# A change to a kernel

A Trainium2 kernel in raw Bass. Each change is traced through the code before it is run; then its result is given, and at the end why.

## The inputs

From the reference program:

~~~python
D_MODEL = 1024
BATCH = 1
SEQ = 256
DEPTH = 1
CTX_LEN = 256
GRID_W = 64
N_HEADS = 8
HEAD_DIM = 64
D_ATTN = N_HEADS * 2 * HEAD_DIM
D_HYENA = D_MODEL
SHORT_CONV = 3
FILTER_EMB = 33
FILTER_ORDER = 64
DECAY_TARGET = 1e-2
FAST_DECAY_PCT = 0.3
SLOW_DECAY_PCT = 1.5
D_FF = 2816
ROPE_THETA = 10000.0
Q_BLOCK = 128
N_MOD = 9
N_PROJ = 3 * D_HYENA + 3 * D_ATTN + 2 * D_MODEL
SPLITS = (3 * D_HYENA, 3 * D_HYENA + D_ATTN, 3 * D_HYENA + 2 * D_ATTN, 3 * D_HYENA + 3 * D_ATTN)
EPS = 1e-6
RWKV_HEAD = 64
RWKV_HEADS = 8
RWKV_DIM = RWKV_HEADS * RWKV_HEAD
W_LORA = 64
A_LORA = 64
G_LORA = 128
DECAY_SCALE = math.exp(-0.5)
LNX_EPS = 64e-5
ATT_HEADS = 8
ATT_KV_HEADS = 2
ATT_HEAD = 64
ATT_DIM = ATT_HEADS * ATT_HEAD
KV_DIM = ATT_KV_HEADS * ATT_HEAD
WINDOW = 128
BLOCK = 128
NEG_INF = -1e30
N_EXPERTS = 16
CAPACITY_FACTOR = 2
EXPERT_FF = 1024
NORM_EPS = 1e-6
RWKV_COLS = 3 * RWKV_DIM + G_LORA + 2 * W_LORA + 2 * A_LORA
_drawn_inputs = setup_inputs
def setup_inputs(seed=0):
    out = dict(first_inputs(seed))
    for name, value in second_inputs(seed + 1).items():
        if name != "x":
            out[name + "_2"] = value
    return out
def setup_inputs(seed=0):
    import zlib
    import numpy as np
    out = dict(_drawn_inputs(seed))
    spreads = {}
    factors = {'norm_g': 3.218,
     'hy_conv_b': 47.46,
     'filt_b1': 5.152,
     'filt_b2': 4.894,
     'filt_b3': 3.166,
     'filt_freq': 8.0,
     'lambda_q1': 5.025,
     'lambda_k1': 7.134,
     'subln_g': 92.349,
     'w_up_f_2': 3.54,
     'w_up_b_2': 3.886,
     'k_k_2': 200.0,
     'ln_x_b_2': 7.825,
     'attn_sink_2': 14.864,
     'a_up_f_2': 2.703,
     'a_up_b_2': 2.935,
     'k_a_2': 3.783,
     'ln_x_w_2': 2.955}
    for name, (base, spread) in spreads.items():
        noise = np.random.default_rng([zlib.crc32(name.encode()), seed]).standard_normal(out[name].shape)
        drawn = base * np.exp(spread * noise) if base else spread * noise
        out[name] = jnp.asarray(drawn.astype(out[name].dtype))
    for name, factor in factors.items():
        out[name] = (out[name] * factor).astype(out[name].dtype)
    return out
~~~

## The kernel

This version passes the check below. Parts that the changes do not touch are left out, as marked.

~~~python
import math
import numpy as np
import concourse.bass as bass
from concourse import mybir
from contextlib import ExitStack
P = 128
D = 1024
T = 256
KD = D // P
D_FF = 2816
FT = D_FF // P
N_MOD = 9
HEADS = 8
N_EXP = 16
CAP = 2 * T // N_EXP
FFT = 2 * T
SLAB = 16 * P
RING = 4
N_HEAD_MODS = 2
ADA_TILES = (N_MOD - N_HEAD_MODS) * KD
ADA_RING = 4
ADA_TURN = 4
IN_TURNS = 5
ADA_IN = IN_TURNS * ADA_TURN
# ... lines 25 to 30 stand in the diff
EX_STEPS = 42
GROUP = 4
N_GROUPS = N_EXP // GROUP
H = P // 2
# ... lines 35 to 42 left out
COLS = [("b_ada", 72), ("g", 48), ("cw0", 24), ("cw1", 24), ("cw2", 24), ("cb", 24), ("hyb", 8), ("subg", 1),
        ("fb", 3), ("ffreq", 1), ("lam", 4), ("nmix", 8), ("mup", 15), ("mun", 15), ("w0", 8), ("a0", 8),
        ("kk", 4), ("ka", 4), ("rk", 4), ("lnw", 4), ("lnb", 4), ("nffn", 8), ("nfin", 8), ("sink", 8)]
COL0 = {}
_at = 0
for _n, _c in COLS:
# ... lines 49 to 55 stand in the diff
_at = 0
for _name, _count in DENSE:
    SLAB0[_name] = _at
    _at += _count
# ... lines 60 to 67 stand in the diff
          ("ffn2_in", {0: 1, 1: 1, 2: 1, 3: 1, 5: 1, 6: 1}), ("ffn2_seven", {0: 10, 1: 10, 2: 9, 3: 9}), ("ffn2_out", _rot(16)),
          ("shift", {0: 4, 1: 3, 2: 3, 3: 3, 5: 1, 6: 1}), ("kkn", {5: 1, 6: 1}), ("lora", {7: 3, 5: 3, 6: 2}),
          ("aq", {b: 1 for b in (7, 5, 6, 0, 1, 2)}), ("toks", {5: 3, 6: 3})]
# ... lines 71 to 74 left out
STAGES += [("gn", {0: 1, 1: 1, 2: 1, 3: 1, 5: 2, 6: 2}), ("batt", {0: 4, 1: 4, 5: 4, 6: 4, 7: 4}),
           ("gates2", _rot(12, (2, 3))), ("proja", _rot(8)), ("projr", _rot(8)), ("wout", _rot(16)),
           ("route", {7: 1, 0: 1, 1: 1, 2: 1}), ("htok", {5: 2, 6: 2}), ("gather0", {1: 1, 5: 1, 0: 1}),
           ("moe", {1: 2 * N_GROUPS + 2, 2: 3 * N_GROUPS + 2, 5: 3 * N_GROUPS, 6: 3 * N_GROUPS}), ("resid", {3: 1, 7: 1, 0: 1})]
FILLS = {}
_n = [0] * 8
for _name, _uses in STAGES:
    FILLS[_name] = list(_n)
# ... lines 83 to 87 left out
def pair_count(at, a, b=0):
    i, q_ = at
    return a * q_ + b if i is None else i * (4 * a) + (a * (2 + q_) + b)
def set_count(at, a, b=0):
# ... lines 92 to 94 left out
EARLY_PAIRS = len(EARLY) // 2
# ... lines 96 to 99 left out
def nth(at, a=1, b=0):
# ... lines 101 to 105 left out
def gate2_at(t):
    return (f"tail{t // 2}", 7, t % 2) if t < 4 else ("gates2", 2 + t % 2, t // 2 - 2)
AQ_BANKS = (7, 5, 6, 0, 1, 2)
# ... lines 109 to 114 stand in the diff
    f32 = np.float32
    out = {}
    t = np.linspace(0.0, 1.0, T, dtype=f32)[:, None]
# ... lines 118 to 124 left out
    tt = np.arange(T)[:, None].astype(np.float64)
# ... lines 126 to 156 left out
    for half in range(2):
# ... lines 158 to 197 left out
def lay_out(inp):
# ... lines 199 to 207 left out
    w2 = g["w_in_2"][0]
# ... lines 209 to 226 left out
    gate, up, down = (np.stack([k_pairs(w) for w in g[n][0]]).reshape(N_GROUPS, GROUP, KD // 2, P, SLAB).swapaxes(1, 2)
# ... lines 228 to 238 left out
    tokens = np.concatenate([xT, cT], axis=2).transpose(1, 0, 2).reshape(P, KD * 2 * T)
# ... lines 240 to 258 left out
    w1 = np.concatenate([g["filt_w1"][0], np.zeros((64 - 33, 64), np.float32)], axis=0)
# ... lines 260 to 272 left out
def build(nc, dram, out_dram):
# ... lines 274 to 277 left out
    mult, add, sub, mx_op, mn_op = ALU.mult, ALU.add, ALU.subtract, ALU.max, ALU.min
    ds = bass.ds
    ctx = ExitStack()
    with ctx:
# ... lines 282 to 287 left out
        arena = sb("arena", [P, N_PAGES * PAGE])
        def page(at, words, a=None):
            lo = int(at * PAGE)
            v = arena[:, lo:lo + words]
            return v if a is None else v.rearrange("p (n a) -> p n a", a=a)
        ring = [page(i, SLAB, P) for i in range(RING)]
        ring_wide = [page(i, SLAB, 256) for i in range(RING)]
# ... lines 295 to 309 left out
        sq = sb("sq", [P, 2 * 512])
        ex_late = [[page(5, D), page(5.5, D)], [page(6, D), page(6.5, D)], [page(4.5, D), sil[:, :]],
                   [page(8, D), page(8.5, D)], [page(10.5, D), sq[:, :]], [page(7, D), page(7.5, D)]]
        sd = sb("sd", [P, 512])
        rstd = sb("rstd", [P, 512])
# ... lines 315 to 319 left out
        fh = sb("fh", [P, 4 * T])
# ... lines 321 to 342 left out
        X = page(4, 4096, 512)
        h1 = page(6, 4096, 512)
        hid1 = page(8, FT * 512, 512)
        y1 = page(14, 4096, 512)
        in_t1 = fh[:, :].rearrange("p (k n) -> p k n", n=T)
        in_t2 = [t_[:, :].rearrange("p (k n) -> p k n", n=T) for t_ in (sd, rstd)]
        in_t4 = page(13.5, 1024, T)
# ... lines 350 to 355 stand in the diff
        Falt = page(19.75, 2 * P, P)
        decay = page(13, 2048, 1024)
        w4 = page(22, 2048)
# ... lines 359 to 362 left out
        rope = page(19.5, 512, 256)
# ... lines 364 to 370 left out
        q_sb = page(22, 2048, 256)
        kT = page(20, 4096, 512)
        vtok = page(14, 4096, 1024)
        gates = page(12, 4096, 256)
# ... lines 375 to 398 left out
        US = page(8, 15 * 256, 256)
# ... lines 400 to 466 left out
        rt = sil[:, 512:1024]
        over, slot = fh[0:N_EXP, 0:2 * T], fh[0:N_EXP, 2 * T:4 * T]
        raw_v = raw[:, :].rearrange("p (s n) -> p s n", n=256)
        ps = [ctx.enter_context(nc.psum_tensor(f"bank{i}", [P, 512], fp32)) for i in range(8)]
        slab_loaded = [sem(f"slab_loaded{i}") for i in range(RING)]
        slab_started = sem("slab_started")
# ... lines 473 to 477 left out
        full = [sem(f"full{i}") for i in range(8)]
        evac = [sem(f"evac{i}") for i in range(8)]
# ... lines 480 to 504 left out
        ws_ready = sem("ws_ready")
        ws_used = sem("ws_used")
        ht_ready = sem("ht_ready")
        in_copied = sem("in_copied")
        in_base = sem("in_base")
# ... lines 510 to 522 left out
        h_ready = sem("h_ready")
# ... lines 524 to 545 left out
        turned = sem("turned")
# ... lines 547 to 575 left out
        x_moved = sem("x_moved")
        fin_scaled = sem("fin_scaled")
        fin_diag = sem("fin_diag")
# ... lines 579 to 585 stand in the diff
            return xsum_ready, xsum_used, X_SUMS[r]
        def square_slot(r, j, n):
            if n > T:
                return sq[:, j % 2 * n:j % 2 * n + n]
            o = (0 if r in OUT_SUMS else 2 * T) + j % 2 * T
            return sq[:, o:o + n]
        def sum_slot(r, n):
            if n > T:
                return rstd[:, 0:n]
            return (sd if r in OUT_SUMS else rstd)[:, T:T + n]
        RESID = (3, 4, 7, 0)
        def take(pe, stage, b, k):
            v = FILLS[stage][b] + k
            if not (isinstance(v, int) and v == 0):
                pe.wait_ge(evac[b], v)
        def got(eng, stage, b, k):
            eng.wait_ge(full[b], FILLS[stage][b] + k + 1)
        def evacuated(eng, stage, b, k):
            eng.wait_ge(evac[b], FILLS[stage][b] + k + 1)
# ... lines 605 to 607 left out
            def do(self, ins):
                self.n += 1
                ins.then_inc(self.s, 1)
            def settle(self):
                self.eng.wait_ge(self.s, self.n)
        class Stream:
# ... lines 614 to 616 left out
            def block(self):
                first = self.at == 0
                if first:
                    s = self.slab % self.n
                    self.eng.wait_ge(self.loaded[s], 16 * (self.slab // self.n + 1) + self.turn)
                blk_ap = self.slots[self.slab % self.n][:, self.at, :]
                self.at = (self.at + 1) % 16
                if self.at == 0:
                    self.slab += 1
                return blk_ap, first
            def whole(self, slots):
                assert self.at == 0
                s = self.slab % self.n
                self.eng.wait_ge(self.loaded[s], 16 * (self.slab // self.n + 1) + self.turn)
                self.slab += 1
                return slots[s]
            def loop(self, i, per):
                assert self.at == 0 and per % self.n == 0
                self.turn = i * (16 * per // self.n)
# ... lines 636 to 641 stand in the diff
        def _(sp):
            sp.dma_start(cond[:, :], dram["cond"]).then_inc(cols_in, 16)
            sp.dma_start(col_sb[:, :], dram["cols"]).then_inc(cols_in, 16)
# ... lines 645 to 650 left out
            for j in range(RING):
                sp.dma_start(ring_flat[j], dram["dense"][j]).then_inc(slab_loaded[j], 16)
            first_mixed = (N_DENSE - 20) // RING
            with sp.Fori(1, first_mixed) as i:
                for j in range(RING):
                    sp.wait_ge(slab_started, i * RING + (j - RING + 2))
                    sp.dma_start(ring_flat[j], dram["dense"][ds(i * RING + j, 1), :, :].rearrange("s p n -> (s p) n"))\
                        .then_inc(slab_loaded[j], 16)
# ... lines 659 to 665 left out
            for m in range(first_mixed * RING, N_DENSE):
                sp.wait_ge(slab_started, m - RING + 2)
                sp.dma_start(ring_flat[m % RING], dram["dense"][m]).then_inc(slab_loaded[m % RING], 16)
# ... lines 669 to 691 left out
            for m in range(N_DENSE - RING, N_DENSE):
                if m < N_DENSE - 1:
                    sp.wait_ge(slab_started, m + 2)
# ... lines 695 to 729 left out
        def _(pool):
# ... lines 731 to 733 left out
            nc.gpsimd.memset(fh[:, 0:T], 0.0).then_inc(zeros_set, 1)
# ... lines 735 to 747 left out
            w = ring[0]
            pool.wait_ge(slab_loaded[0], 16)
            nc.gpsimd.tensor_tensor(in_s1[0], w[:, 8:12, :], w[:, 12:16, :], add).then_inc(ws_ready, 1)
            pool.wait_ge(ws_ready, 1)
            nc.gpsimd.tensor_tensor(in_s2[0], in_s1[0], w[:, 0:4, :], sub).then_inc(ws_ready, 1)
            nc.gpsimd.tensor_tensor(w[:, 8:12, :], w[:, 0:4, :], w[:, 8:12, :], sub).then_inc(ws_ready, 1)
            pool.wait_ge(ws_ready, 2)
# ... lines 755 to 760 stand in the diff
            nc.gpsimd.tensor_tensor(t1, h1[:, 0:4, second], h1[:, 0:4, first], sub).then_inc(tt_ready, 1)
            nc.gpsimd.tensor_tensor(t3, h1[:, 4:8, second], h1[:, 0:4, second], sub).then_inc(tt_ready, 1)
            pool.wait_ge(tt_ready, 1)
            nc.gpsimd.tensor_tensor(t2, h1[:, 4:8, second], t1, sub).then_inc(tt_ready, 1)
            pool.wait_ge(tt_ready, 3)
            nc.gpsimd.tensor_tensor(t4, h1[:, 4:8, first], t2, sub).then_inc(tt_ready, 1)
# ... lines 767 to 825 left out
        def _(pe):
            mm = nc.tensor.matmul
            st = Stream(pe, slab_loaded, slab_started, ring, RING)
            def product(out, k_tiles, rhs, last_sem=None, norm=None, arrived=None):
                for k in range(k_tiles):
                    if norm is not None:
                        pe.wait_ge(h_ready, KD * norm + k + 1)
                    if arrived is not None:
                        arrived(k)
                    w, first = st.block()
                    ins = mm(out, lhsT=w, rhs=rhs(k), start=k == 0, stop=k == k_tiles - 1)
                    if first:
                        ins.then_inc(slab_started, 1)
                if last_sem is not None:
                    ins.then_inc(last_sem, 1)
# ... lines 841 to 859 left out
            def ada_sums(stage, k, kp):
# ... lines 861 to 863 left out
                slab = head_flat[4 * k + kp]
# ... lines 865 to 944 left out
            def in_plain(at, started=True):
                slot = st.slab % RING
                w, a = ring[slot], SETS[at[1] % 2][0]
                pe.wait_ge(slab_loaded[slot], 16 * (st.slab // RING + 1) + st.turn)
# ... lines 949 to 951 left out
                if head:
                    pe.wait_ge(h_ready, 4)
                part(a, 0, lambda k: w[:, k, :], lambda k: h1[:, k, 0:T], slab_started if started else None)
                if head:
                    pe.wait_ge(h_ready, 8)
                part(a, T, lambda k: w[:, 4 + k, :], lambda k: h1[:, 4 + k, 0:T]).then_inc(full[a], 1)
                return w
            def in_summed(at, w, started=False, last=None):
                s, (_, b, c_, d) = at[1] % 2, SETS[at[1] % 2]
                pe.wait_ge(ht_ready, 6)
                pe.wait_ge(ws_ready, pair_count(at, 4, 2))
# ... lines 963 to 965 left out
                pe.wait_ge(ws_ready, pair_count(at, 4, 4))
                take(pe, "ffn1_in", c_, set_count(at, 1))
                part(c_, 0, lambda k: in_s4[s][:, k, :], lambda k: h1[:, 4 + k, T:2 * T])
                part(c_, T, lambda k: w[:, 8 + k, :], lambda k: h1[:, k, T:2 * T]).then_inc(full[c_], 1)
# ... lines 970 to 975 left out
            def ffn1_in():
# ... lines 977 to 990 left out
            def seven_products(stage, use, step, s, tokens, tok, sums, toks_made):
                (a, b), (s1, s2, s4) = TWO_SETS[s], sums
                slot = st.slab % RING
                w = ring[slot]
                pe.wait_ge(slab_loaded[slot], 16 * (st.slab // RING + 1) + st.turn)
# ... lines 996 to 1035 left out
            def last_hidden(made):
                def arrived(k):
                    if k == 0:
                        pe.wait_ge(made, FT - 2)
                    elif k >= FT - 2:
                        pe.wait_ge(made, k + 1)
                return arrived
            ffn1_in()
            for t in range(2 * KD):
                take(pe, "ffn1_out", t % 4, t // 4)
                product(ps[t % 4][:, 0:T], FT, lambda k: x_then_ctx(t, k), full[t % 4],
# ... lines 1047 to 1049 left out
            tiles("z", 24, KD, lambda k: h1[:, k, 0:T], T, norm=1, after=ctx_norms)
            def gated_to_tokens(n):
                kt, half = n // 2, n % 2
                take(pe, "ut", 5 + half, n // 2)
                for q_ in range(4):
# ... lines 1055 to 1084 stand in the diff
                j, half = i // 2, i % 2
                for im in range(2):
                    b = 2 * half + im
                    take(pe, "uspec", b, j)
                    for kt in range(2):
# ... lines 1090 to 1096 stand in the diff
                for f in range(4):
                    ins = mm(ps[ct % 4][:, 0:T], lhsT=Y[:, f, ct * P:ct * P + P], rhs=Finv[:, f, :],
                             start=f == 0, stop=f == 3)
                ins.then_inc(full[ct % 4], 1)
            assert st.at == 0
            for n in range(GATE_PAIRS):
                gate_pair(n)
            def scores(hd):
                for qb in range(2):
                    for m in range(2):
                        b = 2 * m + qb
                        take(pe, "att", b, hd)
                        mm(ps[b][:, :], lhsT=q_sb[64 * m:64 * m + 64, hd, qb * P:qb * P + P],
                           rhs=kT[64 * m:64 * m + 64, hd, :], start=True, stop=True).then_inc(full[b], 1)
            def hyena_out(ks):
                for k in ks:
                    w, first = st.block()
                    ins = mm(ps[4][:, 0:T], lhsT=w, rhs=hy[:, k, :], start=k == 0, stop=k == KD - 1)
                    if first:
                        ins.then_inc(slab_started, 1)
                return ins
            def late_gate(b, lo, hi):
                for k in range(lo, hi):
                    w, first = st.block()
                    ins = mm(ps[b][:, 0:T], lhsT=w, rhs=h1[:, k, 0:T], start=k == 0, stop=k == KD - 1)
                    if first:
                        ins.then_inc(slab_started, 1)
# ... lines 1124 to 1133 stand in the diff
            late_gate(7, 0, 4)
            hyena_out(range(HY_EARLY, 5))
            for hd in range(HEADS):
                if hd + 1 < HEADS:
                    scores(hd + 1)
# ... lines 1139 to 1145 stand in the diff
                    take(pe, "att", 5 + qb, hd)
                    for kt in range(4):
                        ins = nc.tensor.transpose(ps[5 + qb][:, kt * P:kt * P + P],
                                                  prob[:, 4 * (hd % 2) + qb, kt * P:kt * P + P], ident)
                    ins.then_inc(full[5 + qb], 1)
                hyena_out(range(5, KD)).then_inc(full[4], 1)
                evacuated(pe, "att", 5, hd)
                evacuated(pe, "att", 6, hd)
                take(pe, "att", 7, hd)
                for kt in range(4):
# ... lines 1156 to 1190 left out
            def second_hidden(k):
                if k == 0:
                    pe.wait_ge(sv_hid, SEVENS - 2)
                elif k >= FT - 2:
                    pe.wait_ge(sv_hid, SEVENS - FT + k + 1)
            def half_tiles(stage, norm, after):
                held = []
                for half in range(2):
                    for t, b in enumerate(EARLY):
# ... lines 1200 to 1202 left out
                        for k in range(KD):
                            if t == 0:
                                pe.wait_ge(h_ready, KD * (norm + half) + k + 1)
# ... lines 1206 to 1209 left out
                            if first and half == (t > 0):
                                ins.then_inc(slab_started, 1)
# ... lines 1212 to 1245 left out
            def lora_up(n):
                which, d, half = n // 4, n // 2 % 2, n % 2
                b, use = lora_at(n)
# ... lines 1249 to 1255 left out
            for t in range(len(EARLY), 15):
                b, use = shift_at(t)
# ... lines 1258 to 1286 left out
            for tt in range(2):
                for k in range(KD):
                    ins = mm(ps[AQ_BANKS[5]][:, tt * P:tt * P + P], lhsT=h[:, k, tt * P:tt * P + P], rhs=bl[k][0],
                             start=k == 0, stop=k == KD - 1)
                    if tt == 0 and bl[k][1]:
                        ins.then_inc(slab_started, 1)
# ... lines 1293 to 1295 left out
            def gate2(t, lo=0, hi=KD):
                stage, b, use = gate2_at(t)
                if lo == 0:
                    take(pe, stage, b, use)
                for k in range(lo, hi):
                    w, first = st.block()
                    ins = mm(ps[b][:, 0:T], lhsT=w, rhs=h[:, k, :], start=k == 0, stop=k == KD - 1)
                    if first:
                        ins.then_inc(slab_started, 1)
# ... lines 1305 to 1644 left out
            def group_product(banks, kp, lhs, i, step):
                slab = step_slabs(i, step)
# ... lines 1647 to 1742 left out
        def _(act):
# ... lines 1744 to 1748 left out
            act.dma_start(arena[:, 4 * PAGE:6 * PAGE], dram["tokens"]).then_inc(tokens_in, 16)
# ... lines 1750 to 1758 left out
            def root(r, n):
                act.wait_ge(full[4], norm_fill(r) + 1)
                A(sd[:, 0:n], ps[4][:, 0:n], ACT.Sqrt, bias=eps[:, 0:1], scale=1.0 / D).then_inc(evac[4], 1)
# ... lines 1762 to 1788 left out
            act.dma_start(page(19.5, 512), dram["rope"]).then_inc(spectra_in, 16)
# ... lines 1790 to 1793 left out
            def seven_copy(at):
# ... lines 1795 to 1797 left out
                A(sv_p1[s][:, 0, :], ps[a][:, 0:P], ACT.Copy).then_inc(sv_copied, 1)
# ... lines 1799 to 1802 left out
            def in_copy(at):
# ... lines 1804 to 1807 left out
                A(in_up[s][:, 0, :], ps[a][:, 0:T], ACT.Copy).then_inc(in_copied, 1)
# ... lines 1809 to 1818 left out
            def leave(stage, r, y, t, at=0, w=T):
# ... lines 1820 to 1822 left out
                A(y[:, t, at:at + w], ps[n % 4][:, 0:w], ACT.Copy).then_inc(evac[n % 4], 1)
# ... lines 1824 to 1857 left out
            for n in range(24):
                got(act, "z", n % 4, n // 4)
                A((x0, u, zv)[n // 8][:, n % 8, :], ps[n % 4][:, 0:T], ACT.Identity, bias=c("cb", n),
                  scale=c("cw1", n)).then_inc(z_scaled, 1)
                if n == 0:
                    root(3, T)
                elif 4 <= n < 4 + KD:
                    act.wait_ge(x_ready, KD + n - 3)
# ... lines 1866 to 1882 stand in the diff
                A(yc[:, ct, :], ps[ct % 4][:, 0:T], ACT.Copy, scale=tiny[:, 8 + ct:9 + ct]).then_inc(evac[ct % 4], 1)
            act.dma_start(page(19, HEADS * P)[0:HEADS], dram["headbc"]).then_inc(headbc_in, 16)
            def gate_pair_out(n):
                evacuated(act, "gates", TWO_SETS[n % 2][1], n // 2)
                A(gates[:, 2 * n:2 * n + 2, :], sil_v[:, n % 2, :].rearrange("p (a n) -> p a n", n=T), ACT.Sigmoid)\
                    .then_inc(gate_done, 1)
            for n in range(GATE_PAIRS):
                a = TWO_SETS[n % 2][0]
                got(act, "gates", a, n // 2)
                if n > 1:
                    act.wait_ge(sv_base, n - 1)
                A(gate_p1[n % 2][:, 0, :], ps[a][:, 0:P], ACT.Copy).then_inc(sv_copied, 1)
# ... lines 1895 to 1906 left out
            for hd in range(HEADS):
                if hd == 0:
                    exps(1, range(2))
                    got(act, "gate14", 7, 0)
                    A(gates[:, 2 * GATE_PAIRS, :], ps[7][:, 0:T], ACT.Copy).then_inc(evac[7], 1)
# ... lines 1912 to 1919 left out
                A(oT[:, hd, :], ps[7][:, 0:T], ACT.Copy).then_inc(evac[7], 1)
# ... lines 1921 to 1926 left out
            A(gates[:, 2 * GATE_PAIRS + 1, :], ps[6][:, 0:T], ACT.Sigmoid).then_inc(evac[6], 1)
            A(gates[:, 2 * GATE_PAIRS, :], gates[:, 2 * GATE_PAIRS, :], ACT.Sigmoid).then_inc(gate_done, 1)
# ... lines 1929 to 1979 left out
            def lora_out(n):
                which, d, half = n // 4, n // 2 % 2, n % 2
                b, use = lora_at(n)
# ... lines 1983 to 1996 left out
            for t in range(15):
                b, use = shift_at(t)
                got(act, "shift", b, use)
                A(US[:, t, :], ps[b][:, 0:T], ACT.Copy, scale=rt[:, 256 + t:257 + t]).then_inc(us_scaled, 1)
# ... lines 2001 to 2013 left out
            for t in range(5):
                b = AQ_BANKS[t]
                got(act, "aq", b, 0)
                A(qa[:, t, :] if t < 4 else ka, ps[b][:, 0:T], ACT.Copy, scale=0.125 if t < 4 else 1.0).then_inc(evac[b], 1)
            act.wait_ge(keys_ready, 1)
            for k in range(3):
                if k == 2:
                    b = AQ_BANKS[5]
                    got(act, "aq", b, 0)
                    A(va, ps[b][:, 0:T].rearrange("p (k n) -> p k n", n=P), ACT.Copy).then_inc(evac[b], 1)
                for b in (5, 6):
                    got(act, "toks", b, k)
                    dst = Vtok[:, b - 5, :] if k == 0 else toks[:, 2 * (k - 1) + b - 5, :]
                    A(dst, ps[b][:, :], ACT.Copy).then_inc(evac[b], 1)
            evacuated(act, "shift", *shift_at(14))
            A(US[:, US_G, :], US[:, US_G, :], ACT.Sigmoid).then_inc(g_ready, 1)
            def gate2(t):
                stage, b, k = gate2_at(t)
                got(act, stage, b, k)
                A((gates2_kept if t < 2 else gates2)[:, t, :], ps[b][:, 0:T], ACT.Copy).then_inc(evac[b], 1)
            for s in range(2):
# ... lines 2035 to 2043 left out
                for d in range(2):
                    if s:
                        got(act, "tail0", 2 + d, 0)
                    for par in range(1 + s):
                        b = 2 + 4 * d + par
                        got(act, f"wv{s}", b, 0)
                        if s:
                            dst, src = Wsb[d].rearrange("p (j r) n -> p j r n", r=2)[:, :, par, :], ps[b][:, 0:256].rearrange("p (j n) -> p j n", n=64)
                        else:
                            dst, src = Wsb[d], ps[b][:, :].rearrange("p (h n) -> p h n", n=64)
# ... lines 2054 to 2184 left out
        def _(dve):
            V = nc.vector
# ... lines 2187 to 2247 left out
            def weight_sums(at, slab):
                s, slot = at[1] % 2, slab % RING
# ... lines 2250 to 2354 left out
            def in_gate_second(at):
# ... lines 2356 to 2358 left out
                tt_(in_gate[s][:, 1, :], in_up[s][:, 1, :], ps[c_][:, 0:T], add).then_inc(in_third_ready, 1)
                dve.wait_ge(in_third_ready, pair_count(at, 1, 1))
                tt_(in_up[s], in_up[s], ps[c_][:, T:2 * T].unsqueeze(1).to_broadcast([P, 2, T]), add).then_inc(evac[c_], 1)
# ... lines 2362 to 2384 left out
            def token_sums():
                t1, t2, t3, t4 = (tok_t[:, 4 * n:4 * n + 4, :] for n in range(4))
                dve.wait_ge(h_ready, KD * 5)
                tt_(t1, h[:, 0:4, P:T], h[:, 0:4, 0:P], sub).then_inc(tt_ready, 1)
                tt_(t3, h[:, 4:8, P:T], h[:, 0:4, P:T], sub).then_inc(tt_ready, 1)
                dve.wait_ge(tt_ready, 6)
                tt_(t2, h[:, 4:8, P:T], t1, sub).then_inc(tt_ready, 1)
                dve.wait_ge(tt_ready, 7)
                tt_(t4, h[:, 4:8, 0:P], t2, sub).then_inc(tt_ready, 1)
            def step_sums(w, step, s, sums):
# ... lines 2395 to 2397 left out
                tt_(s2[s], s1[s], w[:, 0:4, :], sub).then_inc(sv_ready, 1)
                tt_(w[:, 8:12, :], w[:, 0:4, :], w[:, 8:12, :], sub).then_inc(sv_ready, 1)
                dve.wait_ge(sv_ready, step + 2)
                tt_(s4[s], w[:, 4:8, :], s2[s], sub).then_inc(sv_ready, 1)
            def gate_sums(n):
                slab = SLAB0["gates"] + n
                dve.wait_ge(slab_loaded[slab % RING], 16 * (slab // RING + 1))
# ... lines 2405 to 2407 left out
            def seven_sums(at):
                slab = SLAB0["ffn2_in"] + EARLY_PAIRS + at[1]
                dve.wait_ge(slab_loaded[slab % RING], at[0] * 16 + 16 * (slab // RING + 1))
# ... lines 2411 to 2456 left out
            dve.wait_ge(ws_ready, 4)
# ... lines 2458 to 2465 left out
            V.reciprocal(tiny[:, 8:16], tiny[:, 8:16]).then_inc(kn_ready, 1)
# ... lines 2467 to 2499 left out
            for n in range(24):
                b, dst = n % 4, (x0, u, zv)[n // 8][:, n % 8, :]
# ... lines 2502 to 2504 left out
                stt(dst[:, 0:T - 1], ps[b][:, 1:T], c("cw2", n), dst[:, 0:T - 1], mult, add).then_inc(evac[b], 1)
                if n >= 16:
                    evacuated(dve, "z", b, n // 4)
                    tt_(u[:, n - 16, :], u[:, n - 16, :], dst, mult).then_inc(hyena_ready, 1)
                if n == 0:
                    inverse_root(3, T)
                    for b_ in range(4):
                        evacuated(dve, "ffn1_out", b_, 3)
# ... lines 2513 to 2515 left out
                    settle()
                if 1 <= n <= KD + 1:
                    ctx_residual(n - 1)
# ... lines 2519 to 2540 stand in the diff
                o = slice(half * 512, half * 512 + 512)
                br, bi = 2 * half, 2 * half + 1
                k_alt = Kspec[:, 4, o] if j == 0 else Kspec[:, 1, o]
# ... lines 2544 to 2546 left out
                got(dve, "uspec", br, j)
                do(tt_(Y[:, j, o], ps[br][:, :], Kspec[:, j, o], mult))
                tt_(Y[:, 2 + j, o], ps[br][:, :], Kspec[:, 2 + j, o], mult).then_inc(evac[br], 1)
                got(dve, "uspec", bi, j)
                do(tt_(rt, ps[bi][:, :], Kspec[:, 2 + j, o], mult))
                tt_(raw, ps[bi][:, :], k_alt, mult).then_inc(evac[bi], 1)
                settle()
                do(tt_(Y[:, j, o], Y[:, j, o], rt, sub))
                evacuated(dve, "uspec", bi, j)
# ... lines 2556 to 2561 stand in the diff
            settle()
            tt_(hy, yc, x0, mult).then_inc(hyena_ready, 1)
            for n in range(GATE_PAIRS):
                gate_joins(n)
            def maxima(hd):
                o = 4 * (hd % 2)
                for b in range(4):
                    got(dve, "att", b, hd)
                    do(V.tensor_reduce(tiny[:, 16 + o + b:17 + o + b], ps[b][:, :], AXX, mx_op))
# ... lines 2571 to 2575 left out
            for hd in range(HEADS):
# ... lines 2577 to 2590 left out
                    maxima(hd + 1)
                got(dve, "att", 6, hd)
                V.tensor_copy(pT[:, o:o + 4, P:2 * P], ps[6][:, :].rearrange("p (k n) -> p k n", n=P))\
# ... lines 2594 to 2600 stand in the diff
            V.reciprocal(fh[0:HEADS, 0:T], fh[0:HEADS, T:2 * T]).then_inc(hr_ready, 1)
            settle()
            for j in range(HEADS):
# ... lines 2604 to 2607 left out
            def gated_add(stage, dst, gts, first, n):
                for t in range(KD):
# ... lines 2610 to 2617 left out
                    tt_(rt[:, 0:T], ps[t % 4][:, 0:T], gts[:, first + t, :], mult).then_inc(evac[t % 4], 1)
                    evacuated(dve, stage, t % 4, t // 4)
                    tt_(dst[:, t, :], dst[:, t, :], rt[:, 0:T], add).then_inc(mix_ready, 1)
# ... lines 2621 to 2664 left out
            ts_(rt[:, 256:271], rt[:, 256:271], -1.0, 1.0, mult, add).then_inc(mu_ready, 1)
            inverse_root(12, P)
            normalise(x, h, [(P, T, c("nmix", 0, 8), None, 0)])
            def shifted(t):
                b, dst = shift_at(t)[0], US[:, t, :]
# ... lines 2670 to 2672 left out
                stt(dst[:, 0:T - 1], ps[b][:, 1:T], c("mun", t), dst[:, 0:T - 1], mult, add).then_inc(evac[b], 1)
# ... lines 2674 to 2679 left out
            def kk_sums():
# ... lines 2681 to 2685 left out
                V.tensor_copy(tiny[:, 0:1], nrm[:, 0:1]).then_inc(ss_ready, 1)
# ... lines 2687 to 2749 left out
            for s in range(2):
                for d in range(2):
                    for hd in range(HEADS):
# ... lines 2753 to 2755 left out
                        V.copy_predicated(AM[:, 8 * d + hd, :], keep_bits[:, d, :], ps[b][:, :]).then_inc(evac[b], 1)
# ... lines 2757 to 2977 left out
~~~

## The check

Each version is built for the chip and then run in the instruction-level simulator with its race detector on. The run must end, and the outputs must be finite and agree with the reference within bounds. A version can fail by a data race, a semaphore race, a deadlock, NaN or inf, wrong values, a read of memory that it has not written, or a refusal by the build. The simulator fills memory that was never written with NaN and refuses most reads of bytes that still belong to an earlier tile. The race detector takes semaphore waits and drains, with what follows from them, as order. Queue order serves between TensorE's matmuls and transposes, except in the row-tile case below; on another engine it does not order a compute instruction's write after an earlier compute instruction's read, whatever the distance. It also counts as data races, when nothing orders them, two engines on one PSUM bank and 32-partition quadrant, reads included; two matmuls from different row tiles of one tiling mode into one bank and quadrant; and two Pool instructions in which different Q7 cores both read or both write the same 16 partitions, the cores being counted from each operand's start partition. A wait on an engine's compute instruction covers its earlier compute instructions. Most reads of SBUF or PSUM bytes last written under another tensor's name are refused, padding included.

## Change 1, to the kernel above

~~~diff
--- before.py
+++ after.py
@@ -25,6 +25,7 @@
 ADA_FIRST, ADA_SECOND = 28, 8
 SETS = ((0, 1, 2, 3), (4, 5, 6, 7))
 TWO_SETS = ((0, 1), (2, 3))
+KV_SETS = ((5, 6, 7, 4), (0, 1, 2, 3))
 EX_RING = 16
 EX_LATE = 6
 EX_SINGLE = 24
@@ -49,7 +50,7 @@
     COL0[_n] = _at
     _at += _c
 N_COLS = _at
-DENSE = [("ffn1_in", FT), ("ffn1_out", 22), ("z", 12), ("qk", 8), ("v", 4), ("gates", 7),
+DENSE = [("ffn1_in", FT), ("ffn1_out", 22), ("z", 12), ("q", 4), ("k", 4), ("v", 4), ("gates", 7),
          ("hyout_daout", 9), ("wo", 8), ("ffn2_in", FT), ("ffn2_out", 22), ("rwkv", 18.5 + 12)]
 N_DENSE = int(math.ceil(sum(n for _, n in DENSE)))
 SLAB0 = {}
@@ -60,8 +61,8 @@
 def _rot(n, banks=(0, 1, 2, 3)):
     return {b: len(range(i, n, len(banks))) for i, b in enumerate(banks)}
 STAGES = [("mlp", {5: 3}), ("lam", {5: 1}), ("ada_head", {7: 2, 6: 2}), ("w4", _rot(8)), ("kdft", _rot(10)),
-          ("norm0", {4: 1}), ("ffn1_in", {b: FT // 2 for b in range(8)}), ("ffn1_out", _rot(16)), ("z", _rot(24)), ("qk", _rot(16)), ("ut", {5: 2, 6: 2}), ("v", _rot(12)),
-          ("uspec", {0: 2, 1: 2, 2: 2, 3: 2}), ("v_end", _rot(4)), ("yinv", _rot(8)), ("gates", {0: 4, 1: 4, 2: 3, 3: 3}),
+          ("norm0", {4: 1}), ("ffn1_in", {b: FT // 2 for b in range(8)}), ("ffn1_out", _rot(16)), ("z", _rot(24)), ("q", _rot(8)), ("ut", {5: 2, 6: 2}), ("norms1to4", {4: 4}), ("kv", {b: 3 for b in range(8)}),
+          ("uspec", {0: 2, 1: 2, 2: 2, 3: 2}), ("kv_end", {b: 1 for b in range(8)}), ("yinv", _rot(8)), ("gates", {0: 4, 1: 4, 2: 3, 3: 3}),
           ("gate14", {7: 1}),
           ("att", {0: 8, 1: 8, 2: 8, 3: 8, 5: 8, 6: 8, 7: 8}), ("gate15", {6: 1}), ("onorm", {5: 1, 0: 1, 1: 1, 2: 1, 3: 1}),
           ("daout", _rot(8)), ("wo", _rot(16)),
@@ -109,6 +110,8 @@
 LORA_BANKS = (7, 5, 6)
 def turned_back(s, lv, d):
     return 4 * ((N_LEV - 1) * s + lv - 1) + 2 * d + 2
+def kv_at(n):
+    return ("kv", n // 2) if n < 6 else ("kv_end", 0)
 def lora_at(n):
     return LORA_BANKS[n % 3], n // 3
 def constants():
@@ -350,6 +353,11 @@
         in_s1, in_s2, in_s4 = ([page(at + n / 4, 512, P) for at in (15, 14)] for n in range(3))
         in_gate = [sil_v[:, s, :].rearrange("p (r n) -> p r n", n=T) for s in range(2)]
         in_up = [page(at, 512, T) for at in (15.75, 14.75)]
+        kv_t1, kv_t2, kv_t3 = X[:, 0:4, T:2 * T], X[:, 4:8, T:2 * T], h1[:, 0:4, T:2 * T]
+        kv_t4 = fh[:, :].rearrange("p (k n) -> p k n", n=T)
+        kv_s1, kv_s2, kv_s4 = ([v_.rearrange("p (k n) -> p k n", n=P) for v_ in pair] for pair in (
+            (page(12, 512), sq[:, 0:512]), (page(12.25, 512), sq[:, 512:1024]), (page(12.5, 512), rstd[:, :])))
+        kv_up = [page(13, 512, T), sd[:, :].rearrange("p (r n) -> p r n", n=T)]
         h_dif = page(20, 2048, 1024)
         h_sum = page(21, 2048, 1024)
         k_abs = page(21, 1024, P)
@@ -579,7 +587,7 @@
         out_pool = sem("out_pool")
         block = ctx.enter_context(nc.Block())
         def norm_fill(r):
-            return r + (FT // 2 if r else 0) + (KD if r >= 5 else 0)
+            return r + (FT // 2 if r else 0) + (KD + 4 if r >= 5 else 0)
         def sums(r):
             if r in OUT_SUMS:
                 return osum_ready, osum_used, OUT_SUMS[r]
@@ -636,6 +644,11 @@
             def end_loop(self, per, turns):
                 self.turn = 0
                 self.slab += per * (turns - 1)
+        def kv_blocks(n):
+            slot = (SLAB0["k"] + n) % RING
+            if n < 4:
+                return [ring[slot][:, 4 * i:4 * i + 4, :] for i in range(4)]
+            return [ring_wide[slot][:, k:k + 4, o:o + P] for o in (0, P) for k in (0, 4)]
         def last_fill(q_):
             return (1, (N_GROUPS - 1) * 2 + 1 + q_ // 2) if q_ % 2 == 0 else (2, (N_GROUPS - 1) * 3 + 2 + q_ // 2)
         @block.sync
@@ -755,6 +768,25 @@
             nc.gpsimd.tensor_tensor(in_s4[0], w[:, 4:8, :], in_s2[0], sub).then_inc(ws_ready, 1)
             sum_squares(2, T)
             sum_squares(4, T)
+            pool.wait_ge(h_ready, 3 * KD)
+            nc.gpsimd.tensor_tensor(kv_t1, kv_t3, h1[:, 0:4, 0:T], sub).then_inc(ht_ready, 1)
+            nc.gpsimd.tensor_tensor(kv_t3, h1[:, 4:8, T:2 * T], kv_t3, sub).then_inc(ht_ready, 1)
+            pool.wait_ge(ht_ready, 7)
+            nc.gpsimd.tensor_tensor(kv_t2, h1[:, 4:8, T:2 * T], kv_t1, sub).then_inc(ht_ready, 1)
+            pool.wait_ge(ht_ready, 9)
+            nc.gpsimd.tensor_tensor(kv_t4, h1[:, 4:8, 0:T], kv_t2, sub).then_inc(ht_ready, 1)
+            for n in range(8):
+                slab, s, made = SLAB0["k"] + n, n % 2, 4 * FT + 4 * n
+                w0, w1, w2, w3 = kv_blocks(n)
+                pool.wait_ge(slab_loaded[slab % RING], 16 * (slab // RING + 1))
+                if n > 1:
+                    pool.wait_ge(ws_used, FT + n - 1)
+                nc.gpsimd.tensor_tensor(kv_s1[s], w2, w3, add).then_inc(ws_ready, 1)
+                pool.wait_ge(ws_ready, made + 1)
+                nc.gpsimd.tensor_tensor(kv_s2[s], kv_s1[s], w0, sub).then_inc(ws_ready, 1)
+                nc.gpsimd.tensor_tensor(w2, w0, w2, sub).then_inc(ws_ready, 1)
+                pool.wait_ge(ws_ready, made + 2)
+                nc.gpsimd.tensor_tensor(kv_s4[s], w1, kv_s2[s], sub).then_inc(ws_ready, 1)
             pool.wait_ge(y_ready, 4)
             t1, t2, t3, t4 = (gate_tok[:, 4 * n:4 * n + 4, :] for n in range(4))
             first, second = slice(0, P), slice(P, T)
@@ -1055,30 +1087,51 @@
                     ins = nc.tensor.transpose(ps[5 + half][:, q_ * P:q_ * P + P],
                                               u[:, half * 4 + q_, kt * P:kt * P + P], ident)
                 ins.then_inc(full[5 + half], 1)
-            for n in range(16):
-                w_n = T if n < 8 else 512
-                if n == 8:
-                    pe.wait_ge(h_ready, 3 * KD)
-                take(pe, "qk", n % 4, n // 4)
-                product(ps[n % 4][:, 0:w_n], KD, lambda k: h1[:, k, 0:w_n], full[n % 4])
-                if n == 8:
+            for n in range(KD):
+                take(pe, "q", n % 4, n // 4)
+                product(ps[n % 4][:, 0:T], KD, lambda k: h1[:, k, 0:T], full[n % 4])
+                if n == 4:
                     pe.wait_ge(hyena_ready, 8)
-                if 8 <= n < 12:
-                    gated_to_tokens(n - 8)
-            def values(stage, s):
-                slot = st.slab % RING
-                pe.wait_ge(slab_loaded[slot], 16 * (st.slab // RING + 1))
-                for tt in range(4):
-                    take(pe, stage, tt, s)
-                    for k in range(KD):
-                        ins = mm(ps[tt][:, 0:256], lhsT=h1[:, k, tt * P:tt * P + P], rhs=ring_wide[slot][:, k, :],
-                                 start=k == 0, stop=k == KD - 1)
-                        if tt == 0 and k == 0:
-                            ins.then_inc(slab_started, 1)
-                    ins.then_inc(full[tt], 1)
+                if n >= 4:
+                    gated_to_tokens(n - 4)
+            def kv_part(n, b, o, w, tokens, started=None):
+                for tt in range(1 if n < 4 else 2):
+                    for k in range(4):
+                        if n < 4:
+                            ins = mm(ps[b][:, o:o + T], lhsT=w[:, k, :], rhs=tokens[:, k, :], start=k == 0, stop=k == 3)
+                        else:
+                            ins = mm(ps[b][:, o + tt * P:o + tt * P + P], lhsT=tokens[:, k, tt * P:tt * P + P], rhs=w[:, k, :],
+                                     start=k == 0, stop=k == 3)
+                        if tt == k == 0 and started is not None:
+                            ins.then_inc(started, 1)
+                return ins
+            def kv_seven(n):
+                assert st.slab == SLAB0["k"] + n and st.at == 0
+                s, (a, b, c_, d), (stage, use) = n % 2, KV_SETS[n % 2], kv_at(n)
+                w0, w1, w2, w3 = kv_blocks(n)
+                xa, xb, cb = h1[:, 0:4, 0:T], h1[:, 4:8, 0:T], h1[:, 4:8, T:2 * T]
+                pe.wait_ge(slab_loaded[st.slab % RING], 16 * (st.slab // RING + 1))
                 st.slab += 1
-            for s in range(3):
-                values("v", s)
+                take(pe, stage, a, use)
+                kv_part(n, a, 0, w0, xa, slab_started)
+                kv_part(n, a, T, w1, xb).then_inc(full[a], 1)
+                if n == 0:
+                    pe.wait_ge(ht_ready, 9)
+                take(pe, stage, b, use)
+                pe.wait_ge(ws_ready, 4 * FT + 4 * n + 2)
+                kv_part(n, b, 0, kv_s2[s], kv_t2)
+                kv_part(n, b, T, kv_s1[s], kv_t1).then_inc(full[b], 1)
+                take(pe, stage, c_, use)
+                pe.wait_ge(ws_ready, 4 * FT + 4 * n + 4)
+                kv_part(n, c_, 0, kv_s4[s], cb)
+                kv_part(n, c_, T, w2, kv_t3).then_inc(full[c_], 1)
+                if n == 0:
+                    pe.wait_ge(ht_ready, 10)
+                take(pe, stage, d, use)
+                ins = kv_part(n, d, 0, w3, kv_t4, ws_used)
+                ins.then_inc(full[d], 1)
+            for n in range(7):
+                kv_seven(n)
             evacuated(pe, "ut", 5, 1)
             evacuated(pe, "ut", 6, 1)
             for i in range(4):
@@ -1090,7 +1143,7 @@
                         ins = mm(ps[b][:, :], lhsT=Fu[:, kt, im * T + j * P:im * T + j * P + P],
                                  rhs=utok[:, kt, half * 512:half * 512 + 512], start=kt == 0, stop=kt == 1)
                     ins.then_inc(full[b], 1)
-            values("v_end", 0)
+            kv_seven(7)
             pe.wait_ge(y_ready, 4)
             for ct in range(KD):
                 take(pe, "yinv", ct % 4, ct // 4)
@@ -1124,10 +1177,10 @@
                 if hi == KD:
                     ins.then_inc(full[b], 1)
             pe.wait_ge(turned, 16)
-            for b in range(4):
-                evacuated(pe, "v_end", b, 0)
+            for b in (3, 4):
+                evacuated(pe, "kv_end", b, 0)
             pe.wait_ge(hyena_ready, 9)
-            pe.wait_ge(evac[4], FILLS["att"][4] + 4)
+            pe.wait_ge(evac[4], FILLS["att"][4])
             hyena_out(range(HY_EARLY))
             scores(0)
             take(pe, "gate14", 7, 0)
@@ -1139,7 +1192,7 @@
                 if hd == 0:
                     late_gate(7, 4, KD)
                 if hd:
-                    pe.wait_ge(evac[4], FILLS["att"][4] + 4 + hd)
+                    pe.wait_ge(evac[4], FILLS["att"][4] + hd)
                     hyena_out(range(5))
                 pe.wait_ge(p_ready, hd + 1)
                 for qb in range(2):
@@ -1866,17 +1919,18 @@
                     square(4, n - 4, X[:, n - 4, T:2 * T], T)
                 elif n == 13:
                     root(4, T)
-            for n in range(16):
-                got(act, "qk", n % 4, n // 4)
+            for n in range(KD):
+                got(act, "q", n % 4, n // 4)
                 if n >= 2:
                     act.wait_ge(turned, n - 1)
-                if n >= 8:
-                    A(kT[:, n - 8, T:2 * T], ps[n % 4][:, T:2 * T], ACT.Copy)
                 A(raw_v[:, n % 2, :], ps[n % 4][:, 0:T], ACT.Copy).then_inc(evac[n % 4], 1)
-            for n in range(16):
-                s, tt = n // 4, n % 4
-                got(act, *(("v", tt, s) if s < 3 else ("v_end", tt, 0)))
-                A(vtok[:, tt, s * 256:s * 256 + 256], ps[tt][:, 0:256], ACT.Copy).then_inc(evac[tt], 1)
+            for n in range(8):
+                stage, use = kv_at(n)
+                got(act, stage, KV_SETS[n % 2][0], use)
+                if n > 1:
+                    before, at = kv_at(n - 2)
+                    evacuated(act, before, KV_SETS[n % 2][3], at)
+                A(kv_up[n % 2][:, 0, :], ps[KV_SETS[n % 2][0]][:, 0:T], ACT.Copy).then_inc(in_copied, 1)
             act.wait_ge(kn_ready, 1)
             for ct in range(KD):
                 got(act, "yinv", ct % 4, ct // 4)
@@ -2519,22 +2573,56 @@
                 elif 14 <= n <= 14 + KD:
                     ctx_normalise(n - 14)
             halves_swapped = [(lane + 16) % 32 for lane in range(32)]
-            for n in range(16):
-                dst = q_sb[:, n, :] if n < 8 else kT[:, n - 8, 0:T]
-                evacuated(dve, "qk", n % 4, n // 4)
-                if n >= 2:
-                    dve.wait_ge(turned, n - 1)
-                r = rt[:, (n % 2) * T:(n % 2) * T + T]
-                do(V.stream_shuffle(r, raw_v[:, n % 2, :], halves_swapped))
-                do(tt_(dst, raw_v[:, n % 2, :], rope[:, 0, :], mult))
+            def rotate(dst, m):
+                r = rt[:, m * T:m * T + T]
+                do(V.stream_shuffle(r, raw_v[:, m, :], halves_swapped))
+                do(tt_(dst, raw_v[:, m, :], rope[:, 0, :], mult))
                 settle()
                 do(tt_(r, r, rope[:, 1, :], mult))
                 settle()
                 tt_(dst, dst, r, add).then_inc(turned, 1)
-                if 8 <= n < 12:
-                    kt, half = (n - 8) // 2, n % 2
+            for n in range(KD):
+                evacuated(dve, "q", n % 4, n // 4)
+                if n >= 2:
+                    dve.wait_ge(turned, n - 1)
+                rotate(q_sb[:, n, :], n % 2)
+                if n >= 4:
+                    kt, half = (n - 4) // 2, n % 2
                     got(dve, "ut", 5 + half, kt)
                     V.tensor_copy(utok[:, kt, half * 512:half * 512 + 512], ps[5 + half][:, :]).then_inc(evac[5 + half], 1)
+            def kv_joins(n):
+                (a, b, c_, d), (stage, use), up = KV_SETS[n % 2], kv_at(n), kv_up[n % 2]
+                if n < 4:
+                    xs, cs, view = [raw_v[:, m, :] for m in range(2)], [kT[:, 2 * n + m, T:2 * T] for m in range(2)], lambda v_: v_
+                else:
+                    o = 256 * (n - 4)
+                    xs, cs = ([vtok[:, tt:tt + 2, o + m * P:o + m * P + P] for m in range(2)] for tt in (0, 2))
+                    view = lambda v_: v_.rearrange("p (t n) -> p t n", n=P)
+                def made(m):
+                    if n < 4:
+                        evacuated(dve, stage, (a, d)[m], use)
+                        rotate(kT[:, 2 * n + m, 0:T], m)
+                dve.wait_ge(in_copied, FT + n + 1)
+                if n < 4:
+                    dve.wait_ge(turned, KD + 2 * n)
+                tt_(xs[0], view(up[:, 0, :]), view(ps[a][:, T:2 * T]), add).then_inc(evac[a], 1)
+                made(0)
+                got(dve, stage, b, use)
+                tt_(up[:, 0, :], up[:, 0, :], ps[b][:, 0:T], add).then_inc(in_base, 1)
+                dve.wait_ge(in_base, FT + n + 1)
+                tt_(up[:, 1, :], up[:, 0, :], ps[b][:, T:2 * T], add).then_inc(evac[b], 1)
+                got(dve, stage, c_, use)
+                evacuated(dve, stage, b, use)
+                tt_(cs[0], view(up[:, 1, :]), view(ps[c_][:, 0:T]), add)
+                tt_(cs[1], view(up[:, 1, :]), view(ps[c_][:, T:2 * T]), add)
+                tt_(up[:, 0, :], up[:, 0, :], ps[c_][:, T:2 * T], add).then_inc(evac[c_], 1)
+                got(dve, stage, d, use)
+                evacuated(dve, stage, c_, use)
+                tt_(xs[1], view(up[:, 0, :]), view(ps[d][:, 0:T]), add).then_inc(evac[d], 1)
+                made(1)
+            for n in range(7):
+                kv_joins(n)
+            evacuated(dve, "kv_end", KV_SETS[0][3], 0)
             dve.wait_ge(turned, 16)
             for i in range(4):
                 j, half = i // 2, i % 2
@@ -2556,6 +2644,7 @@
                 evacuated(dve, "uspec", br, j)
                 tt_(Y[:, 2 + j, o], Y[:, 2 + j, o], raw, add).then_inc(y_ready, 1)
             gate_sums(0)
+            kv_joins(7)
             for ct in range(KD):
                 evacuated(dve, "yinv", ct % 4, ct // 4)
                 do(stt(yc[:, ct, :], u[:, ct, :], c("hyb", ct), yc[:, ct, :], mult, add))
@@ -2594,7 +2683,7 @@
                     .then_inc(evac[6], 1)
                 if hd == 0:
                     dve.wait_ge(gate_done, GATE_PAIRS)
-                dve.wait_ge(full[4], FILLS["att"][4] + 4 + hd + 1)
+                dve.wait_ge(full[4], FILLS["att"][4] + hd + 1)
                 tt_(mix[:, hd, :], ps[4][:, 0:T], gates[:, hd, :], mult).then_inc(evac[4], 1)
             do(ts_(tiny[:, 5:6], c("subg"), 1.0 - LAM_INIT, None, mult))
             evacuated(dve, "onorm", 5, 0)
~~~

### Trace

1. Hunks in order.
- `KV_SETS = ((5,6,7,4),(0,1,2,3))`: PSUM banks per step parity.
- `DENSE`: "qk" 8 becomes "q" 4 and "k" 4. SLAB0["k"] = 22+22+12+4 = 60, v = 64, gates = 68.
- `STAGES`: adds q (2 fills on banks 0-3), norms1to4 {4:4}, kv (3 per bank) and kv_end (1 per bank).
- `kv_at`: n<6 gives ("kv", n//2), otherwise ("kv_end", 0).
- New views: kv_t1/t2 in X's context columns, kv_t3 in h1, kv_t4 in fh; kv_s* in page 12-12.75, sq, rstd; kv_up in page 13, sd.
- `norm_fill`: +4 for r≥5.
- `kv_blocks`: four weight blocks per slab.
- Pool: four token sums on ht_ready, 32 weight sums on ws_ready, waits on ws_used.
- PE: q loop, `kv_part`, `kv_seven(0..6)`, later `kv_seven(7)`; att counts on bank 4.
- ACT: q loop and the kv_up copy on in_copied.
- DVE: `rotate`, `kv_joins`, in_base, att count on bank 4.

2. Bank 4 counts. Before norms1to4: norm0 1 + ffn1_in 11 = 12. FILLS["kv"][4] = 16, kv_end 19, att 20. norm_fill(1..4) = 12..15, so four fills sit below 16. norm_fill(5) = 5+11+8+4 = 28 = 20 + 8 att fills. PE's `evac[4] >= FILLS["att"][4] + hd` gives 20 for hd=0, met by kv_joins(6)'s last add. These agree.

3. Set 0 (5,6,7,4) serves n=0,2,4 as kv uses 0,1,2 and n=6 as kv_end 0. Set 1 serves n=1,3,5, then uspec (2 fills), then n=7. STAGES orders kv, uspec, kv_end accordingly, and the ut fills on 5 and 6 come before kv. In each kv_seven and kv_joins every bank a, b, c_, d gets one full and one evac.

4. ht_ready. `in_summed` waits for 6, so Pool's increments are 7 (t1), 8 (t3), 9 (t2), 10 (t4). PE waits 9 before t2/t1 and 10 before t4; 9 covers t3. The second instruction overwrites kv_t3, which the first instruction reads, with no wait between them: `tensor_tensor(kv_t1, kv_t3, h1[...0:T], sub)` then `tensor_tensor(kv_t3, h1[:,4:8,T:2T], kv_t3, sub)`. The check states that queue order on a non-PE engine does not order a write after an earlier read, whatever the distance. `pool.wait_ge(ht_ready, 7)` comes only after the second instruction. The only wait before either is `h_ready >= 24`, which precedes both. Nothing printed orders the write after the read.

5. Test of step 4 against a similar passing pattern. Lines 750-753 read `in_s1 = w[8:12]+w[12:16]`, wait ws_ready 1, then `in_s2`, then overwrite `w[8:12]`. There the wait on 1 covers the read of w[8:12], so the passing code closes that hazard with a line. The gate sums t1, t3 write separate tiles, so they carry no such hazard. The new weight loop also closes it: `wait ws_ready made+1` precedes the `w2` overwrite. The kv_t3 overwrite alone lacks the wait. The Trainium skill, page "GPSIMD Engine Reference", says consecutive Pool instructions are not a barrier, but describes harm for partitions of different cores. Here the cores coincide, yet the detector's rule as stated counts the pair. This is a write-after-read race on h1[:,0:4,256:512], present on every schedule.

6. Other readers of kv_t1/t2's bytes, X[:, :, T:2T]. ACT squares them for norm 4 and ctx_normalise reads them. `h_ready >= 24` follows the context normalisation, if those are increments 17-24 as the old `h_ready 3*KD` wait for 512-wide h1 implies. That closes the overwrite. kv_t4 in fh follows ht_ready 9; earlier fh readers are left out.

7. Weight sums. made = 88+4n; ffn1_in gives 4 per pair over 22, so 88 fits. For n=0 the buffers page 12-12.75 lie inside hid1 (pages 8 to 13.5), read by the ffn1_out matmuls, which precede z and h_ready 24. For n=1, sq and rstd are written with no n>1 wait, but after h_ready 24, which follows norm 4's use of rstd. For n=2 Pool waits `ws_used >= 23`, raised on the first matmul of part d in kv_seven(0), after the parts reading s2, s1 and s4. For n=7 the wait is 28, from kv_seven(5). Closed by that line.

8. Slab ring. Slab m loads after `slab_started >= m-2`, the start of slab m-3 counted from 1, which follows all matmuls of slab m-4. Pool's accesses to slab m-4 are covered, since PE waited for `ws_ready >= made+4` before those matmuls. In kv_seven, PE reads w0 while Pool reads w0 and writes w2; PE reads w2 only after made+4. For n≥4, ring_wide is [P, 8, 256], so k:k+4 with k=0,4 and o=0,128 is in bounds.

9. PSUM. ACT copies ps[a][0:T]; DVE reads ps[a][T:2T] after `in_copied >= 22+n+1`, which also implies full[a]. The two engines are serialised on that bank. In kv_part the groups on one bank are closed one after another, so a later start clears bits but leaves data. Each DVE add has one PSUM input.

10. DVE neighbours in kv_joins. `up[0] += ps[b]` overwrites up[0], read by the xs[0] add. For n<4, `made(0)` waits on evac[a] and closes this. For n≥4, `made(0)` does nothing and only `got(dve, stage, b)` stands between. Does full[b] of step n follow evac[a] of step n? PE takes b on the previous use only, so it does not. This is a second write-after-read with no order, first met at n=4. The later in-place `up[0]` add follows `evacuated(b)`, which covers the read by the up[1] add; cs[0] and cs[1] read only up[1]. ACT's rewrite of kv_up waits on evac[d] of n-2 and is closed.

11. turned. q gives 8 and n=0..3 give 2 each, 16 in total, matching both waits. xs[0] waits `turned >= 8+2n` before writing raw_v.

12. Deadlock. PE's kv_seven(7) follows uspec and needs evac of uspec on banks 0-3, then waits y_ready 4 and takes yinv after kv_end. DVE runs uspec, `gate_sums(0)`, kv_joins(7). gate_sums(0) needs slab 68, which loads once slab_started reaches 66, given by slab 65; its further waits are left out. Pool finishes n=7 before waiting on y_ready. No cycle is printed.

13. Algebra. t1=c0−x0, t3=c1−c0, t2=c1−t1, t4=x1−t2, s1=w2+w3, s2=s1−w0, s3=w0−w2, s4=w1−s2. xs0=w0x0+w1x1. U2=P1+s2t2, U4=U2+s1t1. cs0=U4+s4·c1. With w0=A, w1=B, w2=C, w3=D, the x0 terms are A+(C+D−A)−(C+D)=0; the c0 terms are −(C+D−A)+(C+D)=A; the c1 terms are s2+B−s2=B. Correct. cs1=U4+s3t3: c0 gives A−A+C=C, c1 gives s2+A−C=D. Correct. xs1=U2+s3t3+D·t4: x0 gives C+D−D=C; x1 gives D; c0 gives −s2−s3+D=0; c1 gives s2+s3−D=0. Correct.

14. Counts, banks and values agree. Two unordered write-after-read pairs remain: Pool's overwrite of kv_t3 (steps 4-5), met first and on every schedule, and DVE's overwrite of up[0] for n≥4 (step 10). The forecast is a data race.

Verdict before the run: it fails with a data race (chance of passing: 7 in 100).

### Result

The version passed the check. It also gave the right result on a Trainium2 chip.

## Why change 1 passed

A near version failed with a data race:

~~~text
RaceCondition: Single-core race (core 0)
WRITE(arena) without proper synchronization with prior op READ(arena) which is DVE instruction #703, but this WRITE is only synchronized with DVE instructions through #702.
Prior Instruction I-9433 : DVE TensorTensor wait:S[evac7]>=17 out=[dt.float32@arena_set+29312:[[47104, 128], [1024, 2], [1, 128]]] in=[dt.float32@arena_set+26624:[[47104, 128], [1, 256]], dt.float32@bank4_set:[[512, 128], [1, 256]]] op=AluOpType.add  update:S[evac4]++1
[cut]
~~~

From that version to this one:

~~~diff
--- before.py
+++ after.py
@@ -2623,5 +2623,5 @@
             for n in range(7):
                 kv_joins(n)
-            evacuated(dve, "kv", KV_SETS[0][3], 2)
+            evacuated(dve, "kv_end", KV_SETS[0][3], 0)
             dve.wait_ge(turned, 16)
             for i in range(4):
~~~

The most fragile place is `kv_up[0] = page(13, 512, T)` after `kv_joins(6)`. The message names its last add. Its input `arena_set+26624` is page 13 at 2048 words a page. Its output 29312 is page 14 plus 512+128, which is `xs[1]` for n=6. `evac7>=17` is 2+11+3+1.

The near version waited `evacuated(dve, "kv", 4, 2)`, which is evac[4] ≥ 16+2+1 = 19, already met by n=4. No wait therefore ordered the next write after #703; the message has it ordered only through #702. `evacuated(dve, "kv_end", KV_SETS[0][3], 0)` waits for 19+0+1 = 20, the increment of #703 itself. The writer is cut from the message. It is likely the first uspec write to `Y[:, 2 + j, o]`, whose placement is left out. The rule comes from the check and the message: off TensorE, a write after an earlier read by the same engine needs a wait or an explicit drain, in-place pairs like the two below apart.

The two pairs the trace blamed stand in this passing version with no wait that orders them (`got(dve, stage, b, use)` stands inside the second pair, but `full[b]` does not follow `evac[a]`), so the run disagrees with the check's wording read literally. In both, the later instruction reads the bytes it overwrites (`kv_t3`, `up[:, 0, :]`). The detector likely does not report such an in-place update, but this is inferred and not run in isolation. The chip run gave right values, which does not prove the order in general.

The trace in hindsight. Step 4 ended "Nothing printed orders the write after the read", and steps 5 and 14 made that a certain race. That assumed the rule covers a write whose instruction also reads those bytes. The step never noted that `tensor_tensor(kv_t3, h1[:, 4:8, T:2 * T], kv_t3, sub)` is in place. Step 5 took the wait before the `w[:, 8:12, :]` overwrite as proof of need, but that wait is also required because `in_s2` reads `in_s1`. The same holds for `made + 1`, so neither was evidence. Step 10's second fault, `up[0] += ps[b]` for n≥4, is also in place, is present in this version and was not flagged.

No step visited `evacuated(dve, "kv_end", KV_SETS[0][3], 0)`. Step 10 followed `kv_up` only to ScalarE's rewrite, not past n=6, although `kv_at(6)` prints the change of stage. In step 8, a count of m−2 marks the start of slab m−3 counted from 0, not from 1. Nor did PE wait for `made+4` before all of that slab's matmuls: parts a and b run earlier, and the wait stands before part c_, which is still enough for the reload.

To carry over. When a loop's last trip belongs to a different stage of a fill table, compute the value of the wait after the loop and check that it equals the increment of the last reader of the scratch buffer. Before calling a same-engine write-after-read a certain race, check whether the writer updates those bytes in place, since two such pairs went unflagged in this run.
